# A change to a kernel

A Trainium2 kernel in Tile for eight cores. Each change is traced through the code before it is run; then its result is given, and at the end why.

## The inputs

From the reference program:

~~~python
D_MODEL = 1024
BATCH = 1
SEQ = 256
DEPTH = 2
BLOCK_Q = 128
DIFF_HEADS = 4
DIFF_QK_DIM = 32
DIFF_V_DIM = 64
FOX_HEADS = 6
FOX_HEAD_DIM = 64
MLA_HEADS = 6
MLA_Q_RANK = 256
MLA_KV_RANK = 128
MLA_NOPE_DIM = 64
MLA_ROPE_DIM = 32
MLA_V_DIM = 64
ROPE_THETA = 10000.0
REL_BUCKETS = 32
REL_MAX_DIST = 128
DIFF_WIDTH = DIFF_HEADS * DIFF_V_DIM
FOX_WIDTH = FOX_HEADS * FOX_HEAD_DIM
MLA_WIDTH = MLA_HEADS * MLA_V_DIM
MIX_WIDTH = DIFF_WIDTH + FOX_WIDTH + MLA_WIDTH
IN_SIZES = (
    DIFF_HEADS * 2 * DIFF_QK_DIM,
    DIFF_HEADS * 2 * DIFF_QK_DIM,
    DIFF_WIDTH,
    FOX_WIDTH,
    FOX_WIDTH,
    FOX_WIDTH,
    FOX_HEADS,
    MLA_Q_RANK,
    MLA_KV_RANK,
    MLA_ROPE_DIM,
)
IN_WIDTH = sum(IN_SIZES)
IN_OFFSETS = tuple(int(o) for o in np.cumsum(IN_SIZES)[:-1])
D_FF_DENSE = 2816
N_EXPERTS = 8
TOP_K = 2
D_FF_EXPERT = 3584
N_DENSE = (DEPTH + 1) // 2
N_MOE = DEPTH // 2
NORM_EPS = 1e-6
kernel_name = "hymba_style_diff_fox_mla_moe_trunk"
~~~

The reference program's inputs, by name, type and shape, before any split over the cores:

~~~text
x: bfloat16 [1, 256, 1024]
c: bfloat16 [1, 1024]
w_ada: bfloat16 [2, 1024, 6144]
b_ada: bfloat16 [2, 6144]
attn_norm: bfloat16 [2, 1024]
ffn_norm: bfloat16 [2, 1024]
w_in: bfloat16 [2, 1024, 2342]
b_forget: bfloat16 [2, 6]
diff_lambda: bfloat16 [2, 4, 32]
diff_subln: bfloat16 [2, 64]
rel_bias: bfloat16 [32, 4]
mla_q_norm: bfloat16 [2, 256]
mla_kv_norm: bfloat16 [2, 128]
w_uq: bfloat16 [2, 256, 576]
w_ukv: bfloat16 [2, 128, 768]
w_out: bfloat16 [2, 1024, 1024]
ffn_w_gate: bfloat16 [1, 1024, 2816]
ffn_w_up: bfloat16 [1, 1024, 2816]
ffn_w_down: bfloat16 [1, 2816, 1024]
router_w: bfloat16 [1, 1024, 8]
moe_w_gate: bfloat16 [1, 8, 1024, 3584]
moe_w_up: bfloat16 [1, 8, 1024, 3584]
moe_w_down: bfloat16 [1, 8, 3584, 1024]
final_norm: bfloat16 [1024]
~~~

## The kernel

This version passes the check below. Parts that the changes do not touch are left out, as marked.

~~~python
import math
import numpy as np
import ml_dtypes
import concourse.bass as bass
from concourse import mybir
BF = mybir.dt.bfloat16
F32 = mybir.dt.float32
F16 = mybir.dt.float16
FR = mybir.dt.float32r
I32 = mybir.dt.int32
ALU = mybir.AluOpType
ACT = mybir.ActivationFunctionType
AX = mybir.AxisListType
ALL = ("core_a", "core_b", "hbm")
NEG = -1e30
NSLOT = 10
GROUPS = [list(range(8))]
def input_shard_spec():
    return {
        "w_ada": (None, None, ALL),
        "b_ada": (None, ALL),
        "ffn_w_gate": (None, None, ALL),
        "ffn_w_up": (None, None, ALL),
        "ffn_w_down": (None, ALL, None),
        "moe_w_gate": (None, ALL, None, None),
        "moe_w_up": (None, ALL, None, None),
        "moe_w_down": (None, ALL, None, None),
    }
def _bf(a):
    return np.ascontiguousarray(np.asarray(a, dtype=np.float32).astype(ml_dtypes.bfloat16))
def _t5_bucket(n):
    max_exact = 16
    n = np.maximum(n, 0)
    nf = np.maximum(n, 1).astype(np.float32)
    large = max_exact + (np.log(nf / np.float32(max_exact)) / np.float32(math.log(128 / max_exact)) * np.float32(16)).astype(np.int32)
    large = np.minimum(large, 31)
    return np.where(n < max_exact, n, large)
def _constants():
# ... lines 39 to 41 left out
    bf, fp16 = ml_dtypes.bfloat16, np.float16
    tri = (j[:, None] <= j[None, :]).astype(np.float32).reshape(2, 128, 256).transpose(1, 0, 2).reshape(128, 512)
    pr = np.zeros((128, 2, 128), np.float32)
    for col in range(128):
        d = col % 32
        pr[96 + d, 0, col] = 1
        pr[96 + (d + 16) % 32, 1, col] = 1
    c["id16"] = np.ascontiguousarray(np.concatenate([np.eye(128).astype(bf).view(np.uint16), np.eye(128).astype(fp16).view(np.uint16)], axis=1)).view(bf)
    c["c16"] = np.ascontiguousarray(np.concatenate([
        (p[:, None] < p[None, :]).astype(np.float32).astype(bf).view(np.uint16),
        tri.astype(bf).view(np.uint16), pr.reshape(128, 256).astype(bf).view(np.uint16)], axis=1)).view(bf)
    oh = np.zeros((8, 128, 288), np.float32)
    u = np.arange(288)
    w = np.arange(285)
# ... lines 56 to 67 left out
    cs, sn = np.cos(ang), np.sin(ang) * sign
    sc = np.zeros((128, 4), np.float32)
    sc[:, 0] = np.where(p < 64, 0.0, -(96 ** -0.5))
    sc[:, 1] = np.where(p < 64, -0.125, 0.0)
    bones = (p[:, None] // 64 == p[None, :] // 64).astype(np.float32)
    rep = np.zeros((128, 128), np.float32)
    rep[:32] = p[None, :] % 32 == np.arange(32)[:, None]
    m4 = np.broadcast_to((p[:, None] // 32 == np.arange(4)[None, :])[:, None, :], (128, 2, 4)).reshape(128, 8)
    c["c32"] = np.ascontiguousarray(np.concatenate([
        cs, sn, np.broadcast_to(j.astype(np.float32), (128, 256)), bones, rep, sc, m4], axis=1).astype(np.float32))
    c["pc32"] = np.ascontiguousarray(np.concatenate([
        np.concatenate([cs[:, 32 * r:32 * r + 32], sn[:, 32 * r:32 * r + 32],
                        np.broadcast_to((np.arange(8) == r).astype(np.float32), (128, 8))], axis=1) for r in range(8)], axis=0).astype(np.float32))
    return c
def kernel(tc, ins, outs):
    nc = tc.nc
    V, S, G, T, Y = nc.vector, nc.scalar, nc.gpsimd, nc.tensor, nc.sync
    con = {k: nc.inline_tensor(v, name="c_" + k) for k, v in _constants().items()}
# ... lines 86 to 88 left out
    cp = es.enter_context(tc.sbuf_pool(name="const", bufs=1))
    mp = es.enter_context(tc.sbuf_pool(name="wts", bufs=1))
    ap_ = es.enter_context(tc.sbuf_pool(name="act", bufs=1))
    ps = es.enter_context(tc.psum_pool(name="ps", bufs=1))
    S.preload_act_table_set("natural_log_exp_and_others")
    pid = Y.partition_id()
    def bc(ap, axis, n):
        a = ap.unsqueeze(axis)
        shp = list(a.shape)
        shp[axis] = n
        return a.to_broadcast(shp)
    def psum(shape, tag, bufs, dt=F32):
        return ps.tile(shape, dt, tag=tag, bufs=bufs, name="p_" + tag)
    def act(shape, dt, tag, bufs=1, name=None):
        return ap_.tile(shape, dt, tag=tag, bufs=bufs, name=name or tag)
    def order(i, prev):
        tc.add_manual_dep(i.ins, prev.ins.name, mybir.DependencyInfo(mybir.DependencyClass.NoSync, mybir.DependencyReason.DATA), reason="order")
        return i
    gates = []
    def load(dst, src, slow=False, eng=Y):
        d = eng.dma_start(out=dst, in_=src, allow_slow_non_contiguous=True) if slow else eng.dma_start(out=dst, in_=src)
        for g in gates[-1:]:
            tc.add_manual_dep(d.ins, g.ins.name, mybir.DependencyInfo(mybir.DependencyClass.Sync, mybir.DependencyReason.DATA), reason="pace")
        return d
    def wtile(shape, name):
        return mp.tile(shape, BF, tag="mw", bufs=NSLOT, name=name)
    rows = cp.tile([60, 128], BF, name="rows")
    rowsb = cp.tile([8, 128], BF, name="rowsb")
    load(rows[0:8, :], ins["c"].rearrange("o (k p) -> (o k) p", p=128), eng=S)
    id16 = cp.tile([128, 256], BF, name="id16")
    load(id16[:], con["id16"][:, :])
    ident, identh = id16[:, 0:128], id16[:, 128:256].bitcast(F16)
    xall = act([128, 2, 1024], BF, "hT", name="xall")
    load(xall[:], ins["x"][0].rearrange("(b p) f -> p b f", p=128))
    load(rows[48:60, :], ins["b_ada"].rearrange("l (j p) -> (l j) p", p=128), eng=S)
    load(rows[8:24, :], ins["attn_norm"].rearrange("l (k p) -> (l k) p", p=128), eng=S)
    load(rows[24:40, :], ins["ffn_norm"].rearrange("l (k p) -> (l k) p", p=128), eng=S)
    load(rows[40:48, :], ins["final_norm"].rearrange("(k p) -> k p", p=128), eng=S)
    relb = cp.tile([128, 4], BF, name="relb")
    for g in range(4):
        load(relb[32 * g:32 * g + 32, :], ins["rel_bias"][:, :], slow=True, eng=S)
    wada = {}
    def load_ada(l):
        wada[l] = []
        for hf in range(2):
            w = wtile([128, 4, 768], f"wada{l}{hf}")
            load(w[:], ins["w_ada"][l, hf * 512:(hf + 1) * 512].rearrange("(k p) f -> p k f", p=128))
            wada[l].append(w)
# ... lines 137 to 141 left out
    def load_win(l):
        src = ins["w_in"][l].rearrange("(k p) c -> p k c", p=128)
        wi = wtile([128, 8, 384], f"wi{l}")
        for i, o in enumerate((offA, offB, offC)):
            load(wi[:, :, i * 128:(i + 1) * 128], src[:, :, bass.ds(o, 128)])
        wff = cp.tile([128, 8, 6], BF, name=f"wff{l}")
        load(wff[:], src[:, :, 1920:1926], slow=True)
        return dict(wi=wi, wff=wff)
    def load_mla(l):
        uq = act([128, 2, 576], BF, "uq")
        load(uq[:], ins["w_uq"][l].rearrange("(k p) c -> p k c", p=128))
        ukv = act([128, 768], BF, "ukv")
        load(ukv[:], ins["w_ukv"][l])
        return dict(uq=uq, ukv=ukv)
    def load_wo(l):
        wo = []
        for hf in (1, 0):
            w = wtile([128, 4, 1024], f"wo{l}{hf}")
            load(w[:], ins["w_out"][l, hf * 512:(hf + 1) * 512].rearrange("(k p) c -> p k c", p=128))
            wo.insert(0, w)
        return dict(wo=wo)
    L = [{}, {}]
# ... lines 164 to 166 left out
    cT = cp.tile([128, 8], F32, name="cT")
    V.tensor_copy(cT[:], prow[:])
    csg = cp.tile([128, 8], F32, name="csg")
# ... lines 170 to 173 left out
    cact = cp.tile([128, 8, 2], F16, name="cact")
# ... lines 175 to 178 left out
    vec = cp.tile([128, 68], F32, name="vec")
    V.tensor_copy(vec[:, 0:60], pvec[:])
    mods, As = {}, {}
    def mod_own(l):
        pm = psum([128, 6, 2], "sm", 1)
        for k in range(8):
            for j in range(6):
                T.matmul(pm[:, j, :], wada[l][k // 4][:, k % 4, j * 128:(j + 1) * 128], cact[:, k, :],
                         start=k + j == 0, stop=k == 7, skip_group_check=True)
        mm = cp.tile([128, 6], F32, name=f"mod_own{l}")
        V.tensor_tensor(mm[:], pm[:, :, 0], vec[:, 48 + 6 * l:54 + 6 * l], ALU.add)
        V.tensor_tensor(mm[:], mm[:], pm[:, :, 1], ALU.add)
        return mm, cp.tile([128, 8, 6], F32, name=f"mod{l}")
    def mod_done(l, every):
        mods[l] = every[:].rearrange("p r j -> p (r j)").rearrange("p (c k) -> p c k", k=8)
        for i, (cs, g0) in enumerate(((1, 8 + 8 * l), (4, 24 + 8 * l))):
            a = cp.tile([128, 8], F32, name=f"A{l}{i}")
            V.scalar_tensor_tensor(a[:], mods[l][:, cs, :], 1.0, vec[:, g0:g0 + 8], ALU.add, ALU.mult)
            As[l, i] = a
# ... lines 198 to 200 left out
        cc.wait_inc(cc.sems[0], inc, acquire=[every0[:]])
    mod_done(0, every0)
    ones = cp.tile([128, 128], F32, name="ones")
    V.memset(ones[:], 1.0)
    onesb = cp.tile([128, 128], BF, name="onesb")
    V.memset(onesb[:], 1.0)
    onesr = cp.tile([128, 128], FR, name="onesr")
    V.tensor_copy(onesr[:], ones[:])
    eps = cp.tile([128, 1], F32, name="eps")
    V.memset(eps[:], 1e-6)
    qq = cp.tile([128, 13 * 256], F16, name="qq")
    G.memset(qq[:], 0.0)
    q4 = qq[:].rearrange("p (s a b t) -> p s a b t", s=13, a=2, b=4)
    pts = []
    sq0 = act([128, 8, 256], FR, "kk", name="sq0")
    for g in range(2):
        pt = psum([128, 4, 256], "big", 3, BF)
        for kk in range(4):
# ... lines 219 to 229 left out
    for g in range(2):
        V.tensor_tensor(xr[:, 4 * g:4 * g + 4, :], pts[g][:], bc(rs0[:], 1, 4), ALU.mult)
    gates.append(cc.last_trigger)
    pc16 = cp.tile([128, 544], BF, name="pc16")
    load(pc16[:], con["pc16"][bass.ds(pid * 128, 128), :])
    oht, maskt = pc16[:, 0:288], pc16[:, 288:544]
    L[0].update(load_mla(0))
    load(rowsb[0:4, :], ins["mla_q_norm"].rearrange("l (k p) -> (l k) p", p=128))
    load(rowsb[4:6, :], ins["mla_kv_norm"][:, :])
    for hh in range(2):
        load(rowsb[6:8, hh * 64:(hh + 1) * 64], ins["diff_subln"][:, :])
    bfg = cp.tile([128, 2, 6], BF, name="bfg")
    load(bfg[:], ins["b_forget"][:, :].unsqueeze(0).to_broadcast([128, 2, 6]), slow=True)
    xin = act([32, 1024], BF, "th", 2, name="xin")
    load(xin[:], ins["x"][0, bass.ds(pid * 32, 32), :])
    c16 = cp.tile([128, 896], BF, name="c16")
    load(c16[:], con["c16"][:, :])
    stri, tri, perm = c16[:, 0:128], c16[:, 128:640], c16[:, 640:896]
    c32 = cp.tile([128, 1036], F32, name="c32")
    load(c32[:], con["c32"][:, :])
    rope, iota, bones, repm, scales, m4 = c32[:, 0:512], c32[:, 512:768], c32[:, 768:896], c32[:, 896:1024], c32[:, 1024:1028], c32[:, 1028:1036]
    pc32 = cp.tile([128, 72], F32, name="pc32")
    load(pc32[:], con["pc32"][bass.ds(pid * 128, 128), :])
    ropeq, ownsel = pc32[:, 0:64].rearrange("p (a t) -> p a t", a=2), pc32[:, 64:72]
    dl = cp.tile([128, 2, 4, 32], BF, name="dl")
    load(dl[:], ins["diff_lambda"][:, :, :].unsqueeze(0).to_broadcast([128, 2, 4, 32]), slow=True)
    split_last = [None]
    def split(hi, lo, src):
        split_last[0] = S.copy(hi, src)
        V.tensor_tensor(lo, src, hi, ALU.subtract)
    hc0 = act([128, 2, 8, 256], F16, "hc", name="hc0")
    for k in range(8):
        h32 = act([128, 256], F32, "h32", 3)
        A, B = As[0, 0][:, k:k + 1], mods[0][:, 0, k:k + 1]
# ... lines 264 to 266 left out
        else:
            S.activation(h32[:], xr[:, k, :], ACT.Identity, scale=A, bias=B)
            S.copy(hc0[:, 0, k, :], h32[:])
        V.tensor_tensor(hc0[:, 1, k, :], h32[:], hc0[:, 0, k, :], ALU.subtract)
    relp = cp.tile([128, 156], BF, name="relp")
    V.memset(relp[:], 0.0)
    for g in range(4):
        V.tensor_copy(relp[32 * g:32 * g + 32, 28 + g:156].rearrange("p (h j) -> p h j", j=32)[:, :, 0] if g == 0 else
                      relp[32 * g:32 * g + 32, 28 + g:28 + g + 97:32], relb[32 * g:32 * g + 32, :])
    dbias = cp.tile([128, 256], F32, name="dbias")
    def rel_table():
        pb = psum([128, 256], "acc", 2)
        for m in range(8):
            T.matmul(pb[:], relp[:, 28 - 4 * m:156 - 4 * m], oht[:, 28 - 4 * m:284 - 4 * m], start=m == 0, stop=False)
        T.matmul(pb[:], ident, maskt, start=False, stop=True)
        V.tensor_scalar(dbias[:], pb[:], 32 ** 0.5, None, ALU.mult)
    def own_x():
        pt = psum([128, 8, 32], "tp", 2, BF)
        for k in range(8):
            T.transpose(pt[:, k, :], xin[:, k * 128:(k + 1) * 128], ident[0:32, 0:32])
        x = act([128, 8, 32], F32, "xT", 2)
        V.tensor_copy(x[:], pt[:])
        return x
    def rstd(x):
        sq = act([128, 8, 32], F32, "sqx")
        V.tensor_tensor(sq[:], x[:], x[:], ALU.mult)
        sr = act([128, 32], F32, "sqr")
        V.tensor_reduce(sr[:], sq[:].rearrange("p k t -> p t k"), AX.X, ALU.add)
        pr = psum([128, 32], "sm", 1)
        T.matmul(pr[:], ones[:], sr[:], start=True, stop=True)
        r = act([128, 32], F32, "rsx")
        S.activation(r[:], pr[:], ACT.Ln, bias=eps[:], scale=1.0 / 1024)
        S.activation(r[:], r[:], ACT.Exp, scale=-0.5)
        return r
    def norm_pair(x, A, B):
        r = rstd(x)
        t1 = act([128, 8, 32], F32, "nm1")
        V.tensor_tensor(t1[:], x[:], bc(A[:], 2, 32), ALU.mult)
        V.tensor_tensor(t1[:], t1[:], bc(r[:], 1, 8), ALU.mult)
        V.tensor_tensor(t1[:], t1[:], bc(B, 2, 32), ALU.add)
        hp = act([128, 2, 8, 32], F16, "nmhp")
        split(hp[:, 0], hp[:, 1], t1[:])
        return hp
    def gather_h(h, n):
        hT = act([128, 8, n, 8, 32], F16, "hT")
        with tc.collective(replica_groups=GROUPS, shared_outs=[hT[:]], sems=1) as cc:
            inc = cc.remote_dma_broadcast_einops(hT[:].rearrange("p r a k t -> p r (a k t)"), h[:, 0:n].rearrange("p a k t -> p (a k t)"),
                                                 remote_sem=cc.sems[0], repeat="R p f -> S p R f")
            cc.wait_inc(cc.sems[0], inc, acquire=[hT[:]])
        return hT
    def token_order(hT, n):
        hc = act([128, n, 8, 256], F16, "hc")
        for a in range(n):
            for i in range(2):
                V.tensor_copy(hc[:, a, 4 * i:4 * i + 4, :].rearrange("p k (r t) -> p r k t", r=8), hT[:, :, a, 4 * i:4 * i + 4, :])
        return hc
    def residual(pr, x, g):
        t1 = act([128, 8, 32], F32, "nm1")
        V.tensor_tensor(t1[:], pr[:], bc(g, 2, 32), ALU.mult)
        xn = act([128, 8, 32], F32, "xT", 2)
        V.tensor_tensor(xn[:], x[:], t1[:], ALU.add)
        return xn
    def late_vec():
        pv = psum([128, 8], "tp", 2, BF)
        T.transpose(pv[:], rowsb[:], ident[0:8, 0:8])
        V.tensor_copy(vec[:, 60:68], pv[:])
    def prep(l):
# ... lines 334 to 338 left out
        for k in range(2):
            g = vec[:, 60 + 2 * l + k:61 + 2 * l + k]
            def hv(a, lo, c, o=0, n=None):
                return uqp[:, k, a, lo:lo + 6 * c].rearrange("p (h c) -> p h c", h=6)[:, :, o:o + (n or c)]
            for lo, c, o, n, s0 in ((0, 64, 0, 64, 0), (384, 32, 0, 32, 64), (576, 32, 0, 16, 80), (576, 32, 16, 16, 64)):
                src = uqv[:, k, :, s0:s0 + n]
                S.activation(hv(0, lo, c, o, n), src, ACT.Copy, scale=g)
                V.scalar_tensor_tensor(hv(1, lo, c, o, n), src, g, hv(0, lo, c, o, n), ALU.mult, ALU.subtract)
        ukvg = act([128, 2, 6, 64], BF, "ukvg")
        G.tensor_copy(ukvg[:].rearrange("p a h c -> p h a c"), ukv[:].rearrange("p (h a c) -> p h a c", h=6, a=2))
        lam_init = 0.8 - 0.6 * math.exp(-0.3 * l)
        lp = cp.tile([128, 2, 32], F32, name=f"lp{l}")
        dlv = dl[:, l].rearrange("p (a b) d -> p a b d", b=2)
        V.tensor_tensor(lp[:], dlv[:, :, 0, :], dlv[:, :, 1, :], ALU.mult)
        le = cp.tile([128, 2], F32, name=f"le{l}")
        V.tensor_reduce(le[:], lp[:], AX.X, ALU.add)
        S.activation(le[:], le[:], ACT.Exp)
        nlam = cp.tile([128, 1], F32, name=f"nlam{l}")
        V.tensor_tensor(nlam[:], le[:, 1:2], le[:, 0:1], ALU.subtract)
        V.tensor_scalar(nlam[:], nlam[:], -lam_init, None, ALU.add)
        subg = cp.tile([128, 1], F32, name=f"subg{l}")
        V.tensor_scalar(subg[:], vec[:, 66 + l:67 + l], 1.0 - lam_init, None, ALU.mult)
        w.update(uqp=uqp, ukvg=ukvg, nlam=nlam, subg=subg)
    def attention(l, x, hc, hT, after_exchange):
        w = L[l]
        wi = w["wi"]
        rhs = (lambda a, k: hc[:, a, k, :]) if hT is None else (lambda a, k: hT[:, :, a, k, :])
        qs = act([128, 8, 2, 32], F16, "qs")
# ... lines 367 to 369 left out
        def mmA(k):
            for a in range(2):
                T.matmul(pA[:], wi[:, k, 0:128], rhs(a, k), start=k + a == 0, stop=k + a == 8)
        def mmB(k):
            for a in range(2):
                T.matmul(pB[:], wi[:, k, 128:256], rhs(a, k), start=k + a == 0, stop=k + a == 8)
        def mmC(k):
            for a in range(2):
                for b in range(2):
                    T.matmul(pC[:, b * 128:(b + 1) * 128], hc[:, a, k, b * 128:(b + 1) * 128], wi[:, k, 256:384],
                             start=k + a + b == 0, stop=k + a == 8, skip_group_check=True)
# ... lines 381 to 396 left out
        kk = act([128, 8, 2, 256], F16, "kk")
        vv = act([128, 8, 2, 256], F16, "vv")
        with tc.collective(replica_groups=GROUPS, shared_outs=[qT[:], kk[:], vv[:]], sems=3) as cc:
# ... lines 400 to 405 left out
            cc.wait_inc(cc.sems[0], i1, acquire=[qT[:]])
            cc.wait_inc(cc.sems[1], i2, acquire=[kk[:]])
            cc.wait_inc(cc.sems[2], i3, acquire=[vv[:]])
        gates.append(cc.last_trigger)
# ... lines 410 to 427 left out
        lhx = act([128, 2, 2, 8, 32], F16, "lhx")
        G.tensor_copy(lhx[:].rearrange("p a b h t -> p (a b h) t"), bc(lh[:].rearrange("p a b h -> p (a b h)"), 2, 32))
        after_exchange()
        for mm in range(2):
# ... lines 432 to 441 left out
        def pr3(s, kf):
            q = [q4[:, s, a].rearrange("p b t -> p (b t)") for a in range(2)]
            return [(q[0], kf(0)), (q[0], kf(1)), (q[1], kf(0))]
        def K(r):
            return lambda a: kk[:, r, a, :]
        def Kn(i):
            return lambda a: kn[:, i, a, :]
        def Kr(a):
            return kr[:, a, :]
        triv = tri.rearrange("p (b k) -> p b k", b=2)
        def dec(h0):
            return [(lhx[:, a, b, h0:h0 + 4, :].rearrange("p h t -> p (h t)"), triv[:, b, :]) for a in range(2) for b in range(2)]
        def scores(g):
            sp = psum([128, 256], "big", 3)
            for i, (a, b) in enumerate(g):
                T.matmul(sp[:], a, b, start=i == 0, stop=i == len(g) - 1)
            return sp
# ... lines 459 to 462 left out
        for i, (o, c0, c1) in enumerate(((0, 0, 128), (0, 128, 256), (0, 256, 384), (384, 0, 128), (384, 128, 256), (576, 0, 128), (576, 128, 256))):
# ... lines 464 to 503 left out
        for n, (r0, c0, sl, b0) in enumerate(((0, 0, 10, 2), (32, 0, 10, 3), (64, 0, 11, 0), (96, 0, 11, 1), (0, 1, 12, 2), (32, 1, 12, 3))):
            rw_ = slice(r0, r0 + 32)
            (V.tensor_copy if n % 3 else G.tensor_copy)(q4[rw_, sl, :, b0, :], qx[rw_, 3 + c0])
        krt = act([128, 2, 256], F32, "krt")
# ... lines 508 to 529 left out
        pp = [None]
        nmm = [0]
        def out_proj(ks):
            if pp[0] is None:
                pp[0] = psum([128, 8, 32], "big", 3)
            for k in ks:
                for f in range(8):
                    for a in range(2):
                        T.matmul(pp[0][:, f, :], w["wo"][k // 4][:, k % 4, f * 128:(f + 1) * 128], mg[:, k, a, :],
                                 start=nmm[0] == 0, stop=nmm[0] >= 112, skip_group_check=True)
                        nmm[0] += 1
# ... lines 541 to 605 left out
        pp = pp[0]
        return residual(pp, x, mods[l][:, 2, :])
    def exchange_sum(halves, x, g, extra=None):
        n = halves[0].shape[2]
        recv = [act([128, 8, n, 128], F16, "hc" if i else "hT", name=f"recv{i}") for i in range(2)]
        souts = [r[:] for r in recv] + ([extra[1][:]] if extra else [])
        with tc.collective(replica_groups=GROUPS, shared_outs=souts, sems=2 + bool(extra)) as cc:
            if extra:
                i0 = cc.remote_dma_broadcast_einops(extra[1][:], extra[0][:], remote_sem=cc.sems[2], repeat="R p f -> S p R f")
            incs = [cc.remote_dma_broadcast_einops(recv[i][:].rearrange("p r a f -> p r (a f)"), halves[i].rearrange("p s a f -> p s (a f)"),
                                                   remote_sem=cc.sems[i], rearrange="R p S f -> S p R f") for i in range(2)]
            if extra:
                cc.wait_inc(cc.sems[2], i0, acquire=[extra[1][:]])
            for i in range(2):
                cc.wait_inc(cc.sems[i], incs[i], acquire=[recv[i][:]])
        pr = psum([128, 8, 32], "acc", 2)
        for i in range(2):
            for j in range(8 * n):
                T.matmul(pr[:, 4 * i:4 * i + 4, :].rearrange("p f t -> p (f t)"), identh, recv[i][:, j // n, j % n, :],
                         start=j == 0, stop=j == 8 * n - 1)
        return residual(pr, x, g)
    mchunks = []
    wg_src = ins["moe_w_gate"][0, 0].rearrange("(k p) f -> p k f", p=128)
    wu_src = ins["moe_w_up"][0, 0].rearrange("(k p) f -> p k f", p=128)
    wd_src = ins["moe_w_down"][0, 0].rearrange("(k p) f -> p k f", p=128)
    def load_moe(n):
        for _ in range(n):
            i = len(mchunks)
            if i == 21:
                return
            c, kind = i // 3, i % 3
            if kind == 2:
                t = wtile([128, 4, 1024], "wd")
                load(t[:], wd_src[:, c * 4:(c + 1) * 4, :])
            else:
                t = wtile([128, 8, 512], "wg" if kind == 0 else "wu")
                load(t[:], (wg_src, wu_src)[kind][:, :, c * 512:(c + 1) * 512])
            mchunks.append(t)
    ffn = {}
    def loads0():
        L[0].update(load_wo(0))
        ffn["gu"] = []
        for g, nm in enumerate(("ffn_w_gate", "ffn_w_up")):
            t = wtile([128, 8, 352], f"ffn{g}")
            load(t[:], ins[nm][0].rearrange("(k p) f -> p k f", p=128))
            ffn["gu"].append(t)
        ffn["d"] = wtile([128, 3, 1024], "ffnd")
        load(ffn["d"][:, 0:2, :], ins["ffn_w_down"][0, 0:256].rearrange("(k p) f -> p k f", p=128))
        load(ffn["d"][0:96, 2, :], ins["ffn_w_down"][0, 256:352])
        load_ada(1)
    late_vec()
    rel_table()
    x0 = own_x()
    prep(0)
    xT = attention(0, x0, hc0, None, loads0)
    h = norm_pair(xT, As[0, 1], mods[0][:, 3, :])
    hT = gather_h(h, 2)
    order(S.preload_act_table_set("exp_and_others"), split_last[0])
    actv = act([128, 3, 2, 256], F16, "wT", name="fact")
    for f in range(3):
        n = 128 if f < 2 else 96
        pgu = [psum([128, 256], "big", 3) for _ in range(2)]
        for gi in range(2):
            for k in range(8):
                for a in range(2):
                    mm = T.matmul(pgu[gi][0:n, :], ffn["gu"][gi][:, k, f * 128:f * 128 + n], hT[:, :, a, k, :], start=k + a == 0, stop=k + a == 8)
                    if f + gi + k + a == 0:
# ... lines 673 to 675 left out
                        rw = cp.tile([128, 8, 8], BF, name="rw")
# ... lines 677 to 679 left out
        th = act([128, 256], F32, "th", 2)
        last_tanh = S.activation(th[0:n], pgu[0][0:n], ACT.Tanh, scale=0.5)
# ... lines 682 to 688 left out
    for f in range(8):
        pd = psum([128, 256], "big", 3)
# ... lines 691 to 695 left out
        split(sd[:, :, 0, f % 4, :], sd[:, :, 1, f % 4, :], pd[:].rearrange("p (s t) -> p s t", s=8))
    xT = exchange_sum([sd[:].rearrange("p s a f t -> p s a (f t)") for sd in sends], xT, mods[0][:, 5, :], (mm1, every1))
    mod_done(1, every1)
    def loads1():
        load_moe(5)
    h = norm_pair(xT, As[1, 0], mods[1][:, 0, :])
    hT = gather_h(h, 2)
    xT = attention(1, xT, None, hT, loads1)
    h = norm_pair(xT, As[1, 1], mods[1][:, 3, :])
    pl = psum([32, 8], "sm", 1)
    for k in range(8):
        for a in range(2):
# ... lines 708 to 720 left out
    cmb = act([32, 8], F32, "cmb")
    V.tensor_scalar(cmb[:], lg[:], m8[:, 1:2], e2[:], ALU.is_ge, ALU.mult)
    V.tensor_tensor(cmb[:], cmb[:], ew[:], ALU.mult)
    call = act([32, 8, 8], F32, "call")
    hT = act([128, 8, 256], F16, "hT", name="hTm")
    with tc.collective(replica_groups=GROUPS, shared_outs=[hT[:], call[:]], sems=2) as cc:
        i1 = cc.remote_dma_broadcast_einops(hT[:], h[:, 0].rearrange("p k t -> p (k t)"), remote_sem=cc.sems[0], repeat="R p f -> S p R f")
        i2 = cc.remote_dma_broadcast_einops(call[:], cmb[:], remote_sem=cc.sems[1], repeat="R p f -> S p R f")
        cc.wait_inc(cc.sems[0], i1, acquire=[hT[:]])
        cc.wait_inc(cc.sems[1], i2, acquire=[call[:]])
    gates.append(cc.last_trigger)
    load_moe(21)
    order(S.preload_act_table_set("exp_and_others"), ewi)
    hc = token_order(hT[:].rearrange("p r (a k t) -> p r a k t", a=1, k=8), 1)
# ... lines 735 to 742 left out
    cw = act([128, 2], F32, "cw")
    V.tensor_reduce(cw[:], cws[:].rearrange("p (b r) -> p b r", b=2), AX.X, ALU.add)
    sel = act([128, 2], F32, "sel")
# ... lines 746 to 748 left out
    pp = psum([128, 3], "sm", 1)
# ... lines 750 to 754 left out
    pos = act([128, 2], F32, "pos")
    V.tensor_copy(pos[:], pp[:, 0:2])
    cnt = act([128, 1], I32, "cnt")
    V.tensor_copy(cnt[:], pp[:, 2:3])
    htm = act([128, 2, 8, 128], F16, "kk", name="htm")
    for b in range(2):
        for kk in range(2):
            tp = psum([128, 4, 128], "tp", 2, F16)
            for k2 in range(4):
                T.transpose(tp[:, k2, :], hc[:, 0, kk * 4 + k2, b * 128:(b + 1) * 128], identh)
            (V.tensor_copy if kk else S.copy)(htm[:, b, kk * 4:kk * 4 + 4, :], tp[:])
    FT, CH = 28, 4
    ysend = [act([128, 8, 1, 4, 32], F16, f"ysend{i}") for i in range(2)]
    tanhs = []
    def moe_pass(c0, accumulate):
        C = 128
        P = act([128, 2, C], F16, "P")
        Pw = act([128, 2, C], F16, "Pw")
        for b in range(2):
            V.tensor_scalar(P[:, b, :], iota[:, c0:c0 + C], pos[:, b:b + 1], sel[:, b:b + 1], ALU.is_equal, ALU.mult)
            V.tensor_scalar(Pw[:, b, :], P[:, b, :], cw[:, b:b + 1], None, ALU.mult)
        xg = act([128, 8, C], F16, "lhx", name="xg")
        for k4 in range(2):
            px = psum([128, 4, C], "big", 3)
            for k in range(4):
                for b in range(2):
                    T.matmul(px[:, k, :], htm[:, b, 4 * k4 + k, :], P[:, b, :], start=b == 0, stop=b == 1)
            (V.tensor_copy if k4 else S.copy)(xg[:, 4 * k4:4 * k4 + 4, :], px[:])
        PT = act([128, 2, 128], F16, "PT")
        tp = psum([128, 2, 128], "tp", 2, F16)
        for b in range(2):
            T.transpose(tp[:, b, :], Pw[:, b, :], identh)
        V.tensor_copy(PT[:], tp[:])
        py = [psum([128, 4, C], "acc", 2) for _ in range(2)]
        for c in range(FT // CH):
            if accumulate:
                wgt, wut, wdt = wtile([128, 8, 512], "wg"), wtile([128, 8, 512], "wu"), wtile([128, 4, 1024], "wd")
                Y.dma_start(out=wgt[:], in_=wg_src[:, :, c * 512:(c + 1) * 512])
                Y.dma_start(out=wut[:], in_=wu_src[:, :, c * 512:(c + 1) * 512])
                Y.dma_start(out=wdt[:], in_=wd_src[:, c * 4:(c + 1) * 4, :])
            else:
                wgt, wut, wdt = mchunks[3 * c:3 * c + 3]
            for f in range(CH):
                pgu = psum([128, 2, C], "big", 3)
                for gi, wt in ((0, wgt), (1, wut)):
                    for k in range(8):
                        T.matmul(pgu[:, gi, :], wt[:, k, f * 128:(f + 1) * 128], xg[:, k, :], start=k == 0, stop=k == 7)
                th = act([128, C], F32, "mth", 3)
                tanhs.append(S.activation(th[:], pgu[:, 0, :], ACT.Tanh, scale=0.5))
                V.scalar_tensor_tensor(th[:], th[:], 1.0, pgu[:, 0, :], ALU.add, ALU.mult)
                ac = act([128, C], F16, "mac", 3)
                V.scalar_tensor_tensor(ac[:], th[:], 0.5, pgu[:, 1, :], ALU.mult, ALU.mult)
                fi = c * CH + f
                for ft in range(8):
                    T.matmul(py[ft // 4][:, ft % 4, :], wdt[:, f, ft * 128:(ft + 1) * 128], ac[:],
                             start=fi == 0 and ft % 4 == 0, stop=fi == FT - 1, skip_group_check=True)
        yT = act([128, 8, C], F16, "krt", name="yT")
        ys = act([128, 8, 128], F16, "qs", name="ys")
        for i in range(2):
            (V.tensor_copy if i else S.copy)(yT[:, 4 * i:4 * i + 4, :], py[i][:])
            tp = psum([128, 4, 128], "tp", 2, F16)
            for j in range(4):
                T.transpose(tp[:, j, :], yT[:, 4 * i + j, :], identh)
            (V.tensor_copy if i else S.copy)(ys[:, 4 * i:4 * i + 4, :], tp[:])
            for ft in range(4):
                pd = psum([128, 8, 32], "big", 3)
                T.matmul(pd[:].rearrange("p s t -> p (s t)"), ys[:, 4 * i + ft, :], PT[:].rearrange("p b t -> p (b t)"), start=True, stop=True)
                dst = ysend[i][:, :, 0, ft, :]
                if accumulate:
                    V.tensor_tensor(dst, pd[:], dst, ALU.add)
                else:
                    (V.tensor_copy if ft % 2 else S.copy)(dst, pd[:])
    moe_pass(0, False)
    order(S.preload_act_table_set("natural_log_exp_and_others"), tanhs[-1])
    n_own = nc.values_load(cnt[0:1, 0:1], min_val=0, max_val=256)
    with tc.If(n_own > 128):
        moe_pass(128, True)
    xT = exchange_sum([y[:].rearrange("p s a f t -> p s a (f t)") for y in ysend], xT, mods[1][:, 5, :])
    r = rstd(xT)
    t1 = act([128, 8, 32], F32, "nm1")
    V.tensor_tensor(t1[:], xT[:], bc(vec[:, 40:48], 2, 32), ALU.mult)
# ... lines 836 to 839 left out
        tp = psum([32, 4, 128], "tp", 2, BF)
# ... lines 841 to 843 left out
    ya = mp.tile([32, 8, 512], BF, tag="mw", bufs=NSLOT, name="ya0")
    yb = mp.tile([32, 8, 512], BF, tag="mw", bufs=NSLOT, name="ya1")
# ... lines 846 to 850 left out
    ov = out[0].rearrange("(r t) f -> t r f", r=8)
    for i, t in enumerate(ys_):
        (Y if i else S).dma_start(out=ov[:, :, i * 512:(i + 1) * 512], in_=t[:])
    es.close()
~~~

## The check

Each version is built for the chip and then run in the instruction-level simulator with its race detector on. The run must end, and the outputs must be finite and agree with the reference within bounds. A version can fail by a data race, a semaphore race, a deadlock, NaN or inf, wrong values, a read of memory that it has not written, or a refusal by the build. The simulator fills memory that was never written with NaN and refuses most reads of bytes that still belong to an earlier tile. Tile gives a tile its slot at its first write; tiles of one tag take their slots in the order in which the code first writes them, while other ready work may be reordered; a deadlock over slots is found when the kernel is built. The race detector takes semaphore waits and drains, with what follows from them, as order. Queue order serves between TensorE's matmuls and transposes, except in the row-tile case below; on another engine it does not order a compute instruction's write after an earlier compute instruction's read, whatever the distance. It also counts as data races, when nothing orders them, two engines on one PSUM bank and 32-partition quadrant, reads included; two matmuls from different row tiles of one tiling mode into one bank and quadrant; and two Pool instructions in which different Q7 cores both read or both write the same 16 partitions, the cores being counted from each operand's start partition. A wait on an engine's compute instruction covers its earlier compute instructions. Most reads of SBUF or PSUM bytes last written under another tensor's name are refused, padding included.

## Change 1, to the kernel above

~~~diff
--- before.py
+++ after.py
@@ -14,6 +14,7 @@
 ALL = ("core_a", "core_b", "hbm")
 NEG = -1e30
 NSLOT = 10
+NMO = 8
 GROUPS = [list(range(8))]
 def input_shard_spec():
     return {
@@ -47,8 +48,8 @@
         pr[96 + d, 0, col] = 1
         pr[96 + (d + 16) % 32, 1, col] = 1
     c["id16"] = np.ascontiguousarray(np.concatenate([np.eye(128).astype(bf).view(np.uint16), np.eye(128).astype(fp16).view(np.uint16)], axis=1)).view(bf)
+    c["stri"] = _bf((p[:, None] < p[None, :]).astype(np.float32))
     c["c16"] = np.ascontiguousarray(np.concatenate([
-        (p[:, None] < p[None, :]).astype(np.float32).astype(bf).view(np.uint16),
         tri.astype(bf).view(np.uint16), pr.reshape(128, 256).astype(bf).view(np.uint16)], axis=1)).view(bf)
     oh = np.zeros((8, 128, 288), np.float32)
     u = np.arange(288)
@@ -74,7 +75,8 @@
     rep[:32] = p[None, :] % 32 == np.arange(32)[:, None]
     m4 = np.broadcast_to((p[:, None] // 32 == np.arange(4)[None, :])[:, None, :], (128, 2, 4)).reshape(128, 8)
     c["c32"] = np.ascontiguousarray(np.concatenate([
-        cs, sn, np.broadcast_to(j.astype(np.float32), (128, 256)), bones, rep, sc, m4], axis=1).astype(np.float32))
+        cs, sn, bones, sc], axis=1).astype(np.float32))
+    c["m32"] = np.ascontiguousarray(np.concatenate([np.broadcast_to(j.astype(np.float32), (128, 256)), rep, m4], axis=1).astype(np.float32))
     c["pc32"] = np.ascontiguousarray(np.concatenate([
         np.concatenate([cs[:, 32 * r:32 * r + 32], sn[:, 32 * r:32 * r + 32],
                         np.broadcast_to((np.arange(8) == r).astype(np.float32), (128, 8))], axis=1) for r in range(8)], axis=0).astype(np.float32))
@@ -90,6 +92,8 @@
     mp = es.enter_context(tc.sbuf_pool(name="wts", bufs=1))
     ap_ = es.enter_context(tc.sbuf_pool(name="act", bufs=1))
     ps = es.enter_context(tc.psum_pool(name="ps", bufs=1))
+    scratch = ExitStack()
+    sp_ = [scratch.enter_context(tc.sbuf_pool(name="at", bufs=1))]
     S.preload_act_table_set("natural_log_exp_and_others")
     pid = Y.partition_id()
     def bc(ap, axis, n):
@@ -100,7 +104,9 @@
     def psum(shape, tag, bufs, dt=F32):
         return ps.tile(shape, dt, tag=tag, bufs=bufs, name="p_" + tag)
     def act(shape, dt, tag, bufs=1, name=None):
-        return ap_.tile(shape, dt, tag=tag, bufs=bufs, name=name or tag)
+        return sp_[0].tile(shape, dt, tag=tag, bufs=bufs, name=name or tag)
+    def att(shape, dt, name):
+        return sp_[0].tile(shape, dt, tag=name, bufs=1, name=name)
     def order(i, prev):
         tc.add_manual_dep(i.ins, prev.ins.name, mybir.DependencyInfo(mybir.DependencyClass.NoSync, mybir.DependencyReason.DATA), reason="order")
         return i
@@ -124,7 +130,7 @@
     load(rows[8:24, :], ins["attn_norm"].rearrange("l (k p) -> (l k) p", p=128), eng=S)
     load(rows[24:40, :], ins["ffn_norm"].rearrange("l (k p) -> (l k) p", p=128), eng=S)
     load(rows[40:48, :], ins["final_norm"].rearrange("(k p) -> k p", p=128), eng=S)
-    relb = cp.tile([128, 4], BF, name="relb")
+    relb = att([128, 4], BF, "relb")
     for g in range(4):
         load(relb[32 * g:32 * g + 32, :], ins["rel_bias"][:, :], slow=True, eng=S)
     wada = {}
@@ -144,7 +150,7 @@
         wi = wtile([128, 8, 384], f"wi{l}")
         for i, o in enumerate((offA, offB, offC)):
             load(wi[:, :, i * 128:(i + 1) * 128], src[:, :, bass.ds(o, 128)])
-        wff = cp.tile([128, 8, 6], BF, name=f"wff{l}")
+        wff = att([128, 8, 6], BF, f"wff{l}")
         load(wff[:], src[:, :, 1920:1926], slow=True)
         return dict(wi=wi, wff=wff)
     def load_mla(l):
@@ -208,7 +214,7 @@
     V.tensor_copy(onesr[:], ones[:])
     eps = cp.tile([128, 1], F32, name="eps")
     V.memset(eps[:], 1e-6)
-    qq = cp.tile([128, 13 * 256], F16, name="qq")
+    qq = att([128, 13 * 256], F16, "qq")
     G.memset(qq[:], 0.0)
     q4 = qq[:].rearrange("p (s a b t) -> p s a b t", s=13, a=2, b=4)
     pts = []
@@ -230,7 +236,7 @@
     for g in range(2):
         V.tensor_tensor(xr[:, 4 * g:4 * g + 4, :], pts[g][:], bc(rs0[:], 1, 4), ALU.mult)
     gates.append(cc.last_trigger)
-    pc16 = cp.tile([128, 544], BF, name="pc16")
+    pc16 = att([128, 544], BF, "pc16")
     load(pc16[:], con["pc16"][bass.ds(pid * 128, 128), :])
     oht, maskt = pc16[:, 0:288], pc16[:, 288:544]
     L[0].update(load_mla(0))
@@ -238,20 +244,25 @@
     load(rowsb[4:6, :], ins["mla_kv_norm"][:, :])
     for hh in range(2):
         load(rowsb[6:8, hh * 64:(hh + 1) * 64], ins["diff_subln"][:, :])
-    bfg = cp.tile([128, 2, 6], BF, name="bfg")
+    bfg = att([128, 2, 6], BF, "bfg")
     load(bfg[:], ins["b_forget"][:, :].unsqueeze(0).to_broadcast([128, 2, 6]), slow=True)
     xin = act([32, 1024], BF, "th", 2, name="xin")
     load(xin[:], ins["x"][0, bass.ds(pid * 32, 32), :])
-    c16 = cp.tile([128, 896], BF, name="c16")
+    c16 = att([128, 768], BF, "c16")
     load(c16[:], con["c16"][:, :])
-    stri, tri, perm = c16[:, 0:128], c16[:, 128:640], c16[:, 640:896]
-    c32 = cp.tile([128, 1036], F32, name="c32")
+    tri, perm = c16[:, 0:512], c16[:, 512:768]
+    stri = cp.tile([128, 128], BF, name="stri")
+    load(stri[:], con["stri"][:, :])
+    c32 = att([128, 644], F32, "c32")
     load(c32[:], con["c32"][:, :])
-    rope, iota, bones, repm, scales, m4 = c32[:, 0:512], c32[:, 512:768], c32[:, 768:896], c32[:, 896:1024], c32[:, 1024:1028], c32[:, 1028:1036]
+    rope, bones, scales = c32[:, 0:512], c32[:, 512:640], c32[:, 640:644]
+    m32 = cp.tile([128, 392], F32, name="m32")
+    load(m32[:], con["m32"][:, :])
+    iota, repm, m4 = m32[:, 0:256], m32[:, 256:384], m32[:, 384:392]
     pc32 = cp.tile([128, 72], F32, name="pc32")
     load(pc32[:], con["pc32"][bass.ds(pid * 128, 128), :])
     ropeq, ownsel = pc32[:, 0:64].rearrange("p (a t) -> p a t", a=2), pc32[:, 64:72]
-    dl = cp.tile([128, 2, 4, 32], BF, name="dl")
+    dl = att([128, 2, 4, 32], BF, "dl")
     load(dl[:], ins["diff_lambda"][:, :, :].unsqueeze(0).to_broadcast([128, 2, 4, 32]), slow=True)
     split_last = [None]
     def split(hi, lo, src):
@@ -268,12 +279,12 @@
             S.activation(h32[:], xr[:, k, :], ACT.Identity, scale=A, bias=B)
             S.copy(hc0[:, 0, k, :], h32[:])
         V.tensor_tensor(hc0[:, 1, k, :], h32[:], hc0[:, 0, k, :], ALU.subtract)
-    relp = cp.tile([128, 156], BF, name="relp")
+    relp = att([128, 156], BF, "relp")
     V.memset(relp[:], 0.0)
     for g in range(4):
         V.tensor_copy(relp[32 * g:32 * g + 32, 28 + g:156].rearrange("p (h j) -> p h j", j=32)[:, :, 0] if g == 0 else
                       relp[32 * g:32 * g + 32, 28 + g:28 + g + 97:32], relb[32 * g:32 * g + 32, :])
-    dbias = cp.tile([128, 256], F32, name="dbias")
+    dbias = att([128, 256], F32, "dbias")
     def rel_table():
         pb = psum([128, 256], "acc", 2)
         for m in range(8):
@@ -284,7 +295,7 @@
         pt = psum([128, 8, 32], "tp", 2, BF)
         for k in range(8):
             T.transpose(pt[:, k, :], xin[:, k * 128:(k + 1) * 128], ident[0:32, 0:32])
-        x = act([128, 8, 32], F32, "xT", 2)
+        x = ap_.tile([128, 8, 32], F32, tag="xT", bufs=2, name="x0")
         V.tensor_copy(x[:], pt[:])
         return x
     def rstd(x):
@@ -315,7 +326,7 @@
             cc.wait_inc(cc.sems[0], inc, acquire=[hT[:]])
         return hT
     def token_order(hT, n):
-        hc = act([128, n, 8, 256], F16, "hc")
+        hc = act([128, n, 8, 256], F16, "hc" if n == 2 else "ys")
         for a in range(n):
             for i in range(2):
                 V.tensor_copy(hc[:, a, 4 * i:4 * i + 4, :].rearrange("p k (r t) -> p r k t", r=8), hT[:, :, a, 4 * i:4 * i + 4, :])
@@ -323,7 +334,7 @@
     def residual(pr, x, g):
         t1 = act([128, 8, 32], F32, "nm1")
         V.tensor_tensor(t1[:], pr[:], bc(g, 2, 32), ALU.mult)
-        xn = act([128, 8, 32], F32, "xT", 2)
+        xn = ap_.tile([128, 8, 32], F32, tag="xT", bufs=2, name="xn")
         V.tensor_tensor(xn[:], x[:], t1[:], ALU.add)
         return xn
     def late_vec():
@@ -347,10 +358,10 @@
         ukvg = act([128, 2, 6, 64], BF, "ukvg")
         G.tensor_copy(ukvg[:].rearrange("p a h c -> p h a c"), ukv[:].rearrange("p (h a c) -> p h a c", h=6, a=2))
         lam_init = 0.8 - 0.6 * math.exp(-0.3 * l)
-        lp = cp.tile([128, 2, 32], F32, name=f"lp{l}")
+        lp = att([128, 2, 32], F32, f"lp{l}")
         dlv = dl[:, l].rearrange("p (a b) d -> p a b d", b=2)
         V.tensor_tensor(lp[:], dlv[:, :, 0, :], dlv[:, :, 1, :], ALU.mult)
-        le = cp.tile([128, 2], F32, name=f"le{l}")
+        le = att([128, 2], F32, f"le{l}")
         V.tensor_reduce(le[:], lp[:], AX.X, ALU.add)
         S.activation(le[:], le[:], ACT.Exp)
         nlam = cp.tile([128, 1], F32, name=f"nlam{l}")
@@ -634,6 +645,11 @@
             if i == 21:
                 return
             c, kind = i // 3, i % 3
+            big = NSLOT <= i < NSLOT + NMO
+            def wtile(shape, name):
+                if big:
+                    return sp_[0].tile(shape, BF, tag="mo", bufs=NMO, name=name)
+                return mp.tile(shape, BF, tag="mw", bufs=NSLOT, name=name)
             if kind == 2:
                 t = wtile([128, 4, 1024], "wd")
                 load(t[:], wd_src[:, c * 4:(c + 1) * 4, :])
@@ -697,10 +713,14 @@
     xT = exchange_sum([sd[:].rearrange("p s a f t -> p s a (f t)") for sd in sends], xT, mods[0][:, 5, :], (mm1, every1))
     mod_done(1, every1)
     def loads1():
-        load_moe(5)
+        load_moe(6)
     h = norm_pair(xT, As[1, 0], mods[1][:, 0, :])
     hT = gather_h(h, 2)
     xT = attention(1, xT, None, hT, loads1)
+    scratch.close()
+    moe_scratch = ExitStack()
+    sp_[0] = moe_scratch.enter_context(tc.sbuf_pool(name="moe", bufs=1, reuse_waits="tile"))
+    load_moe(2)
     h = norm_pair(xT, As[1, 1], mods[1][:, 3, :])
     pl = psum([32, 8], "sm", 1)
     for k in range(8):
@@ -722,9 +742,11 @@
     V.tensor_scalar(cmb[:], lg[:], m8[:, 1:2], e2[:], ALU.is_ge, ALU.mult)
     V.tensor_tensor(cmb[:], cmb[:], ew[:], ALU.mult)
     call = act([32, 8, 8], F32, "call")
-    hT = act([128, 8, 256], F16, "hT", name="hTm")
+    hT = act([128, 8, 256], F16, "yT", name="hTm")
     with tc.collective(replica_groups=GROUPS, shared_outs=[hT[:], call[:]], sems=2) as cc:
         i1 = cc.remote_dma_broadcast_einops(hT[:], h[:, 0].rearrange("p k t -> p (k t)"), remote_sem=cc.sems[0], repeat="R p f -> S p R f")
+        gates.append(cc.last_trigger)
+        load_moe(1)
         i2 = cc.remote_dma_broadcast_einops(call[:], cmb[:], remote_sem=cc.sems[1], repeat="R p f -> S p R f")
         cc.wait_inc(cc.sems[0], i1, acquire=[hT[:]])
         cc.wait_inc(cc.sems[1], i2, acquire=[call[:]])
@@ -755,8 +777,8 @@
     pos = act([128, 2], F32, "pos")
     V.tensor_copy(pos[:], pp[:, 0:2])
     cnt = act([128, 1], I32, "cnt")
-    V.tensor_copy(cnt[:], pp[:, 2:3])
-    htm = act([128, 2, 8, 128], F16, "kk", name="htm")
+    V.tensor_scalar(cnt[:], pp[:, 2:3], 1.0, None, ALU.max)
+    htm = act([128, 2, 8, 128], F16, "htm")
     for b in range(2):
         for kk in range(2):
             tp = psum([128, 4, 128], "tp", 2, F16)
@@ -765,70 +787,76 @@
             (V.tensor_copy if kk else S.copy)(htm[:, b, kk * 4:kk * 4 + 4, :], tp[:])
     FT, CH = 28, 4
     ysend = [act([128, 8, 1, 4, 32], F16, f"ysend{i}") for i in range(2)]
-    tanhs = []
-    def moe_pass(c0, accumulate):
-        C = 128
-        P = act([128, 2, C], F16, "P")
-        Pw = act([128, 2, C], F16, "Pw")
+    C = 256
+    shp = {}
+    for E, eng in ((T, mybir.EngineType.PE), (S, mybir.EngineType.Activation), (V, mybir.EngineType.DVE)):
+        n_own = nc.values_load(cnt[0:1, 0:1], engines=[eng], min_val=1, max_val=256)
+        shp[E] = [E.shape_register(0)]
+        if E is not T:
+            shp[E].append(E.shape_register(1))
+        shp[E].append(E.move_shape(shp[E][:], [[(1, n_own)], [(1, n_own), (C, 2)]][:len(shp[E])]))
+    def dyn(E, fn, out, in_, k=0):
+        r = shp[E][k]
+        return order(fn(out.shape_from_register(r), in_.shape_from_register(r)), shp[E][-1])
+    def acopy(o, i):
+        return S.activation(o, i, ACT.Copy)
+    def mm(out, w, x, start, stop):
+        r = shp[T][0]
+        return order(T.matmul(out.shape_from_register(r), w, x.shape_from_register(r), start=start, stop=stop, skip_group_check=True), shp[T][-1])
+    P = act([128, 2, C], BF, "P")
+    Pw = act([128, 2, C], F16, "Pw")
+    for b in range(2):
+        V.tensor_scalar(P[:, b, :], iota[:], pos[:, b:b + 1], sel[:, b:b + 1], ALU.is_equal, ALU.mult)
+    xg = act([128, 8, C], BF, "xg")
+    yT = act([128, 8, C], F16, "yT", name="yT")
+    G.memset(yT[:], 0.0)
+    for k2 in range(4):
+        px = psum([128, 2, C], "big", 3)
+        for k in range(2):
+            for b in range(2):
+                mm(px[:, k, :], htm[:, b, 2 * k2 + k, :], P[:, b, :], k + b == 0, b == 1)
+        E = V if k2 % 2 else S
+        dyn(E, V.tensor_copy if k2 % 2 else acopy, xg[:, 2 * k2:2 * k2 + 2, :], px[:], 1)
+    for b in range(2):
+        V.tensor_scalar(Pw[:, b, :], P[:, b, :], cw[:, b:b + 1], None, ALU.mult)
+    PT = act([128, 2, 2, 128], F16, "PT")
+    tp = psum([128, 2, 2, 128], "sm", 1, F16)
+    for hf in range(2):
         for b in range(2):
-            V.tensor_scalar(P[:, b, :], iota[:, c0:c0 + C], pos[:, b:b + 1], sel[:, b:b + 1], ALU.is_equal, ALU.mult)
-            V.tensor_scalar(Pw[:, b, :], P[:, b, :], cw[:, b:b + 1], None, ALU.mult)
-        xg = act([128, 8, C], F16, "lhx", name="xg")
-        for k4 in range(2):
-            px = psum([128, 4, C], "big", 3)
-            for k in range(4):
-                for b in range(2):
-                    T.matmul(px[:, k, :], htm[:, b, 4 * k4 + k, :], P[:, b, :], start=b == 0, stop=b == 1)
-            (V.tensor_copy if k4 else S.copy)(xg[:, 4 * k4:4 * k4 + 4, :], px[:])
-        PT = act([128, 2, 128], F16, "PT")
-        tp = psum([128, 2, 128], "tp", 2, F16)
-        for b in range(2):
-            T.transpose(tp[:, b, :], Pw[:, b, :], identh)
-        V.tensor_copy(PT[:], tp[:])
-        py = [psum([128, 4, C], "acc", 2) for _ in range(2)]
-        for c in range(FT // CH):
-            if accumulate:
-                wgt, wut, wdt = wtile([128, 8, 512], "wg"), wtile([128, 8, 512], "wu"), wtile([128, 4, 1024], "wd")
-                Y.dma_start(out=wgt[:], in_=wg_src[:, :, c * 512:(c + 1) * 512])
-                Y.dma_start(out=wut[:], in_=wu_src[:, :, c * 512:(c + 1) * 512])
-                Y.dma_start(out=wdt[:], in_=wd_src[:, c * 4:(c + 1) * 4, :])
-            else:
-                wgt, wut, wdt = mchunks[3 * c:3 * c + 3]
-            for f in range(CH):
-                pgu = psum([128, 2, C], "big", 3)
-                for gi, wt in ((0, wgt), (1, wut)):
-                    for k in range(8):
-                        T.matmul(pgu[:, gi, :], wt[:, k, f * 128:(f + 1) * 128], xg[:, k, :], start=k == 0, stop=k == 7)
-                th = act([128, C], F32, "mth", 3)
-                tanhs.append(S.activation(th[:], pgu[:, 0, :], ACT.Tanh, scale=0.5))
-                V.scalar_tensor_tensor(th[:], th[:], 1.0, pgu[:, 0, :], ALU.add, ALU.mult)
-                ac = act([128, C], F16, "mac", 3)
-                V.scalar_tensor_tensor(ac[:], th[:], 0.5, pgu[:, 1, :], ALU.mult, ALU.mult)
-                fi = c * CH + f
-                for ft in range(8):
-                    T.matmul(py[ft // 4][:, ft % 4, :], wdt[:, f, ft * 128:(ft + 1) * 128], ac[:],
-                             start=fi == 0 and ft % 4 == 0, stop=fi == FT - 1, skip_group_check=True)
-        yT = act([128, 8, C], F16, "krt", name="yT")
-        ys = act([128, 8, 128], F16, "qs", name="ys")
-        for i in range(2):
-            (V.tensor_copy if i else S.copy)(yT[:, 4 * i:4 * i + 4, :], py[i][:])
-            tp = psum([128, 4, 128], "tp", 2, F16)
+            T.transpose(tp[:, hf, b, :], Pw[:, b, hf * 128:(hf + 1) * 128], identh)
+    V.tensor_copy(PT[:], tp[:])
+    py = [psum([128, 2, C], ("acc", "tp")[i // 2], 2) for i in range(4)]
+    for c in range(FT // CH):
+        wgt, wut, wdt = mchunks[3 * c:3 * c + 3]
+        for f in range(CH):
+            pgu = psum([128, 2, C], "big", 3)
+            for gi, wt in ((0, wgt), (1, wut)):
+                for k in range(8):
+                    mm(pgu[:, gi, :], wt[:, k, f * 128:(f + 1) * 128], xg[:, k, :], gi + k == 0, k == 7)
+            th = act([128, C], F32, "mth", 3)
+            last_tanh = dyn(S, lambda o, i: S.activation(o, i, ACT.Tanh, scale=0.5), th[:], pgu[:, 0, :])
+            V.scalar_tensor_tensor(th[:], th[:], 1.0, pgu[:, 0, :], ALU.add, ALU.mult)
+            ac = act([128, C], BF, "mac", 3)
+            V.scalar_tensor_tensor(ac[:], th[:], 0.5, pgu[:, 1, :], ALU.mult, ALU.mult)
+            fi = c * CH + f
+            for ft in range(8):
+                mm(py[ft // 2][:, ft % 2, :], wdt[:, f, ft * 128:(ft + 1) * 128], ac[:], fi == 0 and ft % 2 == 0, fi == FT - 1)
+    order(S.preload_act_table_set("natural_log_exp_and_others"), last_tanh)
+    ys = act([128, 2, 8, 128], F16, "ys", name="ys")
+    for i in range(4):
+        E = V if i % 2 else S
+        dyn(E, V.tensor_copy if i % 2 else acopy, yT[:, 2 * i:2 * i + 2, :], py[i][:], 1)
+    for i in range(2):
+        tp = psum([128, 2, 4, 128], "tp", 2, F16)
+        for hf in range(2):
             for j in range(4):
-                T.transpose(tp[:, j, :], yT[:, 4 * i + j, :], identh)
-            (V.tensor_copy if i else S.copy)(ys[:, 4 * i:4 * i + 4, :], tp[:])
-            for ft in range(4):
-                pd = psum([128, 8, 32], "big", 3)
-                T.matmul(pd[:].rearrange("p s t -> p (s t)"), ys[:, 4 * i + ft, :], PT[:].rearrange("p b t -> p (b t)"), start=True, stop=True)
-                dst = ysend[i][:, :, 0, ft, :]
-                if accumulate:
-                    V.tensor_tensor(dst, pd[:], dst, ALU.add)
-                else:
-                    (V.tensor_copy if ft % 2 else S.copy)(dst, pd[:])
-    moe_pass(0, False)
-    order(S.preload_act_table_set("natural_log_exp_and_others"), tanhs[-1])
-    n_own = nc.values_load(cnt[0:1, 0:1], min_val=0, max_val=256)
-    with tc.If(n_own > 128):
-        moe_pass(128, True)
+                T.transpose(tp[:, hf, j, :], yT[:, 4 * i + j, hf * 128:(hf + 1) * 128], identh)
+            (V.tensor_copy if hf else S.copy)(ys[:, hf, 4 * i:4 * i + 4, :], tp[:, hf])
+        for ft in range(4):
+            pd = psum([128, 8, 32], "big", 3)
+            for hf in range(2):
+                T.matmul(pd[:].rearrange("p s t -> p (s t)"), ys[:, hf, 4 * i + ft, :], PT[:, hf].rearrange("p b t -> p (b t)"), start=hf == 0, stop=hf == 1)
+            (V.tensor_copy if ft % 2 else S.copy)(ysend[i][:, :, 0, ft, :], pd[:])
     xT = exchange_sum([y[:].rearrange("p s a f t -> p s a (f t)") for y in ysend], xT, mods[1][:, 5, :])
     r = rstd(xT)
     t1 = act([128, 8, 32], F32, "nm1")
@@ -851,4 +879,5 @@
     ov = out[0].rearrange("(r t) f -> t r f", r=8)
     for i, t in enumerate(ys_):
         (Y if i else S).dma_start(out=ov[:, :, i * 512:(i + 1) * 512], in_=t[:])
+    moe_scratch.close()
     es.close()
~~~

### Trace

1. The diff, in order.
 - `NMO = 8` is new. `c["stri"]` and `c["m32"]` are split from `c16` and `c32`, giving widths 768, 128, 644 and 392.
 - Pool "at" holds `act` and `att` tiles. `relb`, `wff`, `qq`, `pc16`, `bfg`, `c16`, `c32`, `dl`, `relp`, `dbias`, `lp` and `le` move there. `xT` stays in `ap_`.
 - `token_order` uses tag "ys" for n = 1. Weight chunks 10 to 17 get tag "mo".
 - `load_moe(6)`, `load_moe(2)` and `load_moe(1)` replace the early load of 5. "at" closes and "moe" opens with `reuse_waits="tile"`.
 - `hTm` takes tag "yT", `cnt` is clamped to at least 1, and `htm` gets its own tag.
 - The two-pass MoE becomes one pass with shape registers and C = 256. PSUM tags are big, sm, acc and tp; `P`, `xg` and `ac` become BF.
 - `moe_scratch.close()` comes before `es.close()`.

2. Constants. The old `c16` was 128 + 512 + 256 = 896. Without `stri` it is 768, with `tri` at 0:512 and `perm` at 512:768. The new `c32` is 256 + 256 + 128 + 4 = 644, and the slices end at 640 and 644. `m32` is 256 + 128 + 8 = 392, sliced 0:256, 256:384 and 384:392. The concatenation order matches the slices, and both new tiles have a load. These indices close.

3. Does a tile of "at" outlive `scratch.close()`? `xn` and `x0` come from `ap_`, while `vec`, `ones`, `eps`, `pc32`, `stri`, `m32`, `nlam` and `subg` come from `cp`. `xT` after attention 1 is a `residual` output in `ap_`. The printed later code uses `iota`, which is in `m32`. Later `act` calls read `sp_[0]` when called, so they get the new pool. Some router lines are left out and are not guessed at. No printed line reads a closed tile.

4. Weight slots. Chunks 0 and 1 are loaded before attention 1, chunks 2 to 7 inside it, chunks 8 and 9 after the pool switch, chunk 10 in the collective and the rest at `load_moe(21)`. For i = 9, `10 <= 9` is false, so the tag is mw. For i = 10 to 17 there are eight tiles on eight "mo" slots. Chunks 18 to 20 are mw again and are the 11th to 13th expert tiles, so they take the slots of chunks 0, 1 and 2. Those are released after c = 0, which needs only chunks 0 to 2. The last trip, c = 6, reads 18 to 20, and trips 3 to 5 can run without them. There is no cycle.

5. Do tags "yT" and "ys" cross? `hTm` is 8*256*2 = 4096 bytes and so is `yT`. `G.memset(yT[:], 0.0)` reuses the slot after `token_order` has read `hTm`. `hc` under "ys" is read by the `htm` transposes before `ys` is first written. Tile supplies the release waits, and neither new owner is needed to finish its predecessor's readers.

6. PSUM flags. `px` is [128, 2, 256] fp32, 2048 bytes, one bank. `mm(..., k + b == 0, b == 1)` starts only at k = 0, b = 0. The k = 1, b = 0 matmul then finds its columns' bits clear and overwrites, and b = 1 accumulates. This is the skill page on PSUM's idiom of `first_mm` only on the first matmul in the bank. `pgu` follows it with `gi + k == 0`. For `py`, fi = 0, ft = 0 starts bank 0; ft = 1 is its other half without a start; ft = 7 is the second half of `py[3]`. Later fi accumulate, and fi = 27 stops. The totals are 3 + 2 + 2 + 1 = 8 banks.

7. Later transposes. Tag "tp" holds `py[2]` and `py[3]`. All four are copied into `yT` before the `tp` tiles need the slots. `PT` is fp16, its PSUM source is fp16 of 1024 bytes, and the VectorE copy reads PSUM but writes SBUF. Mixing fp16 `htm` with bf16 `P` keeps 16-bit operands on both sides; selections of 0 and 1 are exact in bf16.

8. Which columns does the dynamic path write? Take n_own = 64. `mm` applies `shape_from_register(r)` to both the output and the moving operand, so `px[:, k, 0:64]` is written. The 2-D shape `[(1, n_own), (C, 2)]` copies columns 0:64 of two planes into `xg`. The gate and up matmuls read only `xg[:, k, 0:64]`. `xg` beyond the count is never read.

9. `yT` beyond the count. It is copied with the same 2-D shape, but the transposes read all of `yT[:, 4 * i + j, hf * 128:(hf + 1) * 128]`. At hf = 1, columns 128:256 were not copied. The preceding `G.memset(yT[:], 0.0)` writes them under the name `yT`, so they hold zero. The scatter with `PT` multiplies finite zeros. This suspicion closes.

10. Does the same hold for `th` and `pgu`? First trip, c = 0, f = 0: the matmuls write `pgu[:, 0, 0:64]` and `pgu[:, 1, 0:64]`. `dyn(S, ..., th[:], pgu[:, 0, :])` writes `th[:, 0:64]`. Next comes `V.scalar_tensor_tensor(th[:], th[:], 1.0, pgu[:, 0, :], ALU.add, ALU.mult)` with no shape register. It reads 256 columns of `th` and of `pgu`. No line writes `th[:, 64:256]` before this; there is no memset of either tile. The SBUF bytes lie in pool "moe", over memory that was either under "at" tiles or never written. The PSUM bytes are those of an earlier "big" tile.

11. Could the values be harmless? Columns do not mix in that op, and `mm(..., ac[:], ...)` reads only `ac[:, 0:64]`, so `py` stays finite. That settles the output but not the read itself: the check counts a read of unwritten memory and refuses bytes last written under another tensor's name. The second op reads `pgu[:, 1, :]` whole too, so the gap is there twice.

12. Middle and last trips. By f = 3 the `th` slot was written whole by VectorE under an older `th` name, and the new tile again has only 64 columns of its own. `pgu` at c = 6, f = 3 has a predecessor in its bank as well. Only n_own = 256 would cover everything. With 256 tokens, two of eight experts each, the mean is 64.

13. Shape registers. Each engine gets its own load and its own registers, `cnt` is at least 1, and `dyn` and `mm` order each use after `move_shape`. There are no zero-length shapes. The Trainium skill does not say more on shape registers of compute operands.

14. Weighing. Slots, banks, flags and pool lifetimes close. The whole-width VectorE reads in step 10 do not, and they are met on the first expert trip on any schedule unless the core's expert takes all tokens. The forecast is a refused read of bytes that the tile never wrote. The remaining doubt is whether the simulator marks the static extent of a dynamic write as written.

Verdict before the run: it reads memory that it has not written, or goes out of bounds (chance of passing: 33 in 100).

### Result

The version read memory that it had not written, or went out of bounds.

~~~text
concourse.bass_interp.WorkerFailure: Worker process crashed during simulation: 1 (exit code 1), 2 (exit code 1), 3 (exit code 1), 4 (exit code 1), 5 (exit code 1), 6 (exit code 1), 7 (exit code 1)
Worker 1 raised RuntimeError: Attempt to read data for sbuf tensor mth_2295 (id: 282) accessed memory that's potentially conflicting with
- w0_1718 (line 107, id: 203)
- vm_1719 (line 107, id: 204)
~~~

## Trying a fix

Step 10 found this fault. `mth_2295` is `th`: Tanh writes n_own columns, the unshaped `scalar_tensor_tensor` reads 256, and the rest still belongs to `w0_1718` and `vm_1719`, both allocated at line 107. `pgu` is overread likewise, so both need zeros under their own names.

~~~diff
--- before.py
+++ after.py
@@ -827,12 +827,16 @@
     V.tensor_copy(PT[:], tp[:])
     py = [psum([128, 2, C], ("acc", "tp")[i // 2], 2) for i in range(4)]
+    pgus = [psum([128, 2, C], "big", 3) for _ in range(3)]
+    ths = [act([128, C], F32, "mth", 3) for _ in range(3)]
+    for z in pgus + ths:
+        V.memset(z[:], 0.0)
     for c in range(FT // CH):
         wgt, wut, wdt = mchunks[3 * c:3 * c + 3]
         for f in range(CH):
-            pgu = psum([128, 2, C], "big", 3)
+            pgu = pgus[(c * CH + f) % 3]
             for gi, wt in ((0, wgt), (1, wut)):
                 for k in range(8):
                     mm(pgu[:, gi, :], wt[:, k, f * 128:(f + 1) * 128], xg[:, k, :], gi + k == 0, k == 7)
-            th = act([128, C], F32, "mth", 3)
+            th = ths[(c * CH + f) % 3]
             last_tanh = dyn(S, lambda o, i: S.activation(o, i, ACT.Tanh, scale=0.5), th[:], pgu[:, 0, :])
             V.scalar_tensor_tensor(th[:], th[:], 1.0, pgu[:, 0, :], ALU.add, ALU.mult)
~~~

Three `pgu` and three `th` tiles are zeroed once and rotate through all 28 trips, so every column read was written under its own name, and columns beyond the count stay zero. The same three slots per tag are used, so no space is added, and `px` is finished before them and `pd` comes after. The risk is the treatment of zeroed PSUM columns once the first matmul clears the bank's bits, or a fault hidden so far. Chance of passing: 77 in 100.

The patched version passed the check.

The run confirms that zeroed `ths` and `pgus` under lasting names end the refusal; the patched version was not run on a chip. It cures the reads and keeps the one-pass design. By the code it changes no value that reaches the output, so what it mends is the check's rule on reads. It adds a wait: the first expert matmuls in each `pgus` bank now wait for its memset, which follows the `px` copies. No run tested the PSUM zeroing alone. The printed lines show no other place to mend: `yT` is zeroed, and `ac` is written whole.

## Why change 1 failed

The rule comes from the check's text: in most reads, every byte that the instruction reads must have been written under the same tile's name, even where its result is discarded. Before the change, Tanh and the matmuls wrote all C = 128 columns, which protected both operands. By the code, a chip would compute stale tails and discard them, since `mm` reads only `n_own` columns of `ac` (not run on a chip).

The trace in hindsight. The forecast was right. Steps 10 and 11 decided it: a partial write by the dynamic Tanh, a whole read by VectorE, and a tail that never reaches `py`. The message settles step 14's doubt: the static extent of a dynamic write does not count as written.

Step 12 describes later trips, which the failing run does not test: the refused bytes still belonged to `w0` and `vm`, so that slot had not yet been written whole under an older `th`. That puts the refusal in one of the first three trips. The 64 columns in step 12 follow the count assumed in step 8, not a printed one.

Step 10's second operand, the `pgu` tail, is not named by the message. The patched version zeroes it together with `th` by `V.memset(z[:], 0.0)`, so no run shows whether that read would have been refused too.

To carry over. When a write is narrowed by a shape register, check every later reader of that tile: most reads that take more than the narrowed write covered must either be narrowed too or find the rest written under the same tile's name. The check's rule makes no exception for a PSUM operand, though only the SBUF read was shown refused here.
